# A change to a kernel

A Trainium2 kernel in raw Bass. Each change is traced through the code before it is run; then its result is given, and at the end why.

## The inputs

From the reference program:

~~~python
D_MODEL = 1024
BATCH = 1
SEQ = 1024
DEPTH = 2
DEC_BATCH = 8
DEC_SEQ = 8
PAST_LEN = 8192
PAGE_SIZE = 128
N_MIXERS = 2
N_RET_LAYERS = (DEPTH + 1) // 2
N_SSM_LAYERS = DEPTH // 2
RET_HEADS = 4
RET_DK = D_MODEL // RET_HEADS
RET_DV = 2 * RET_DK
RET_VW = RET_HEADS * RET_DV
RET_IN = 2 * RET_HEADS * RET_DK + 2 * RET_VW
SSM_DINNER = 2 * D_MODEL
SSM_HEADDIM = 64
SSM_HEADS = SSM_DINNER // SSM_HEADDIM
SSM_GROUPS = 8
SSM_DSTATE = 128
SSM_CONV = 4
SSM_CONVDIM = SSM_DINNER + 2 * SSM_GROUPS * SSM_DSTATE
SSM_IN = 2 * SSM_DINNER + 2 * SSM_GROUPS * SSM_DSTATE + SSM_HEADS
CHUNK = 128
ROPE_BASE = 10000.0
EPS = 1e-6
kernel_name = "retnet_mamba2_interleaved_decode_step"
_drawn_inputs = setup_inputs
def setup_inputs(seed: int = 0) -> dict:
    key = jax.random.key(seed)
    ks = jax.random.split(key, 24)
    nr, ns = N_RET_LAYERS, N_SSM_LAYERS
    f32 = jnp.float32
    dt0 = jnp.exp(jax.random.uniform(ks[17], (ns, SSM_HEADS), f32) * (math.log(0.1) - math.log(0.001)) + math.log(0.001))
    return {
        "x_prompt": jax.random.normal(ks[0], (BATCH, SEQ, D_MODEL), f32),
        "x_sample": jax.random.normal(ks[1], (DEC_BATCH, DEC_SEQ, D_MODEL), f32),
        "state_ret": 0.1 * jax.random.normal(ks[2], (nr, DEC_BATCH, RET_HEADS, RET_DK, RET_DV), f32),
        "state_ssm": 0.1 * jax.random.normal(ks[3], (ns, DEC_BATCH, SSM_HEADS, SSM_DSTATE, SSM_HEADDIM), f32),
        "state_conv": jax.random.normal(ks[4], (ns, DEC_BATCH, SSM_CONV - 1, SSM_CONVDIM), f32),
        "ret_norm": 1.0 + 0.02 * jax.random.normal(ks[5], (nr, D_MODEL), f32),
        "ret_w_in": jax.random.normal(ks[6], (nr, D_MODEL, RET_IN), f32) * D_MODEL ** -0.5,
        "ret_head_norm": 1.0 + 0.02 * jax.random.normal(ks[7], (nr, RET_VW), f32),
        "ret_w_out": jax.random.normal(ks[8], (nr, RET_VW, D_MODEL), f32) * RET_VW ** -0.5,
        "ssm_norm": 1.0 + 0.02 * jax.random.normal(ks[9], (ns, D_MODEL), f32),
        "ssm_w_in": jax.random.normal(ks[10], (ns, D_MODEL, SSM_IN), f32) * D_MODEL ** -0.5,
        "ssm_conv_w": jax.random.normal(ks[11], (ns, SSM_CONV, SSM_CONVDIM), f32) * SSM_CONV ** -0.5,
        "ssm_conv_b": 0.01 * jax.random.normal(ks[12], (ns, SSM_CONVDIM), f32),
        "ssm_dt_bias": dt0 + jnp.log(-jnp.expm1(-dt0)),
        "ssm_a_log": jnp.log(jax.random.uniform(ks[13], (ns, SSM_HEADS), f32, 1.0, 16.0)),
        "ssm_d": 1.0 + 0.02 * jax.random.normal(ks[14], (ns, SSM_HEADS), f32),
        "ssm_gate_norm": 1.0 + 0.02 * jax.random.normal(ks[15], (ns, SSM_DINNER), f32),
        "ssm_w_out": jax.random.normal(ks[16], (ns, SSM_DINNER, D_MODEL), f32) * SSM_DINNER ** -0.5,
        "final_norm": 1.0 + 0.02 * jax.random.normal(ks[18], (D_MODEL,), f32),
    }
def setup_inputs(seed=0):
    import zlib
    import numpy as np
    out = dict(_drawn_inputs(seed))
    spreads = {}
    factors = {'ret_head_norm': 3.385,
     'ssm_conv_b': 3.686,
     'ssm_d': 7.986,
     'ssm_gate_norm': 4.233,
     'final_norm': 2.895}
    for name, (base, spread) in spreads.items():
        noise = np.random.default_rng([zlib.crc32(name.encode()), seed]).standard_normal(out[name].shape)
        drawn = base * np.exp(spread * noise) if base else spread * noise
        out[name] = __import__('jax').numpy.asarray(drawn.astype(out[name].dtype))
    for name, factor in factors.items():
        out[name] = (out[name] * factor).astype(out[name].dtype)
    return out
~~~

## The kernel

This version passes the check below. Parts that the changes do not touch are left out, as marked.

~~~python
import numpy as np
import concourse.bass as bass
from concourse import mybir
from contextlib import ExitStack
F32 = mybir.dt.float32
F32R = mybir.dt.float32r
ALU = mybir.AluOpType
ACT = mybir.ActivationFunctionType
P = 128
D = 1024
SEQ = 1024
DB, DS = 8, 8
NS = DB * DS
# ... lines 14 to 17 left out
BANK = 512
NCH = SEQ // P
RH, RDK, RDV = 4, 256, 512
# ... lines 21 to 23 left out
SG, SHG, SDS, SHD = 8, 4, 128, 64
# ... lines 25 to 40 left out
    same = (t[:, None] // DS) == (t[None, :] // DS)
# ... lines 42 to 78 left out
def phase_input(nc, sb, ps, sem, A, xT):
    NT = (T + P - 1) // P
    with ExitStack() as ctx:
# ... lines 82 to 88 left out
        with nc.Block() as block:
# ... lines 90 to 111 left out
            def _(act):
                for t in range(NT):
# ... lines 114 to 116 left out
                    nc.scalar.activation(xT[:, :, P * t:P * t + r], src, ACT.Copy).then_inc(copied, 1)
class NormParts:
    pass
def norm_parts(nc, sb, ps, sem, ctx, tag, src, norm_dram, A, hi, lo, src_dram=None):
# ... lines 121 to 133 left out
    def low(tt, k, done):
        tt(lo[:, k, :], xn[:, k % XN, :], hi[:, k, :], ALU.subtract).then_inc(done, 1)
# ... lines 136 to 149 left out
    def roots_and_high(act, total):
# ... lines 151 to 156 left out
        for k in range(KD):
            act.wait_ge(normed, k + 1)
            nc.scalar.activation(hi[:, k, :], xn[:, k % XN, :], ACT.Copy).then_inc(hi_done, 1)
# ... lines 160 to 192 left out
def phase_project(nc, sb, ps, sem, tag, K, w, segments, hi, lo, out, A, resid=None, params=None, O=None,
# ... lines 194 to 197 left out
    with ExitStack() as ctx:
# ... lines 199 to 216 left out
        if norm:
            norm = norm_parts(nc, sb, ps, sem, ctx, *norm, A, hi, lo)
# ... lines 219 to 228 left out
        prods, halves = sem(tag + "prods"), sem(tag + "halves")
# ... lines 230 to 256 left out
        with nc.Block() as block:
            @block.sync
            def _(sp):
# ... lines 260 to 266 left out
                for i, ks in enumerate(parts):
                    sp.dma_start(raw[:, 0, ks, :], w_v[:, ks, 0:P]).then_inc(first_in[i], 16)
# ... lines 269 to 305 left out
            def _(act):
                def split(n, s, u):
                    act.wait_ge(raw_in[s], 16 * (u + s))
                    nc.scalar.activation(whi[:, s, :, :], raw[:, s, :, :], ACT.Copy).then_inc(hi_done, 1)
                if norm:
                    norm.squares(act)
                for i, ks in enumerate(parts):
                    dma_wait(act, first_in[i], 1)
                    nc.scalar.activation(whi[:, 0, ks, :], raw[:, 0, ks, :], ACT.Copy).then_inc(first_hi, 1)
# ... lines 315 to 322 left out
                def conv_in(n, s):
# ... lines 324 to 333 left out
                    nc.scalar.activation(xs[:, :, TAP - 1:], acc_ps[:, s, full, rest:TB].rearrange("p (b t) -> p b t", b=DB),
                                         ACT.Copy).then_inc(cin_in, 1)
# ... lines 336 to 344 left out
                def body(u, first, last, kind):
                    for s in range(2):
# ... lines 347 to 354 left out
                        if kind == "copy":
# ... lines 356 to 358 left out
                            nc.scalar.activation(res[:, s, :].rearrange("p (b t) -> p b t", b=BLK), src,
                                                 ACT.Copy).then_inc(res_done, 1)
                            act.wait_ge(res_done, n + 1)
                            act.sem_inc(ps_free, 1)
                        if kind == "rope":
                            if not first:
                                act.wait_ge(prods, 2 * u)
                                act.wait_ge(halves, 2 * u)
                            nc.scalar.activation(mid[:, s, m0:m0 + T].rearrange("p (b t) -> p b t", b=BLK), src,
                                                 ACT.Copy).then_inc(ps_free, 1)
# ... lines 369 to 374 left out
                if "conv" in kinds:
                    for i in range(CONVDIM // P // BT):
                        act.wait_ge(tails_turned, i + 1)
                        nc.scalar.activation(tail_rows[:, i * BT * P:(i + 1) * BT * P].rearrange("r (b n) -> r b n", b=BLK),
                                             acc_ps[0:CTAIL, i, :, :], ACT.Copy).then_inc(tails_taken, 1)
# ... lines 380 to 413 left out
            def _(pool):
                def body(u, first, last, kind):
# ... lines 416 to 421 left out
                    if kind == "conv":
                        for s in range(2):
# ... lines 424 to 426 left out
                            nc.gpsimd.tensor_copy(xs[:, :, 0:TAP - 1], params[:, bass.ds(m, 1), TAP + 1:CROWS].rearrange(
                                "p o (b t) -> p (o b) t", b=DB)).then_inc(pre_in, 1)
# ... lines 429 to 431 left out
                            nc.gpsimd.tensor_copy(tails[:, bass.ds(m, 1), TAP - 1:CTAIL].rearrange(
                                "p o (b t) -> p (o b) t", b=DB), xs[:, :, DS:]).then_inc(tails_out, 1)
# ... lines 434 to 443 left out
            def _(dve):
                def split(n, s):
                    dve.wait_ge(hi_done, n + 1)
                    nc.vector.tensor_tensor(wlo[:, s, :, :], raw[:, s, :, :], whi[:, s, :, :],
                                            ALU.subtract).then_inc(lo_done, 1)
                if norm:
                    norm.pairs(dve)
                for i, ks in enumerate(parts):
                    dve.wait_ge(first_hi, i + 1)
                    nc.vector.tensor_tensor(wlo[:, 0, ks, :], raw[:, 0, ks, :], whi[:, 0, ks, :],
                                            ALU.subtract).then_inc(first_lo, 1)
# ... lines 455 to 478 left out
                def body(u, first, last, kind):
# ... lines 480 to 511 left out
                    if kind == "rope":
# ... lines 513 to 516 left out
                        nc.vector.tensor_tensor(prod[:, 2, :], mid[:, 1, 0:T], sin[:, :], ALU.mult).then_inc(halves, 1)
                        nc.vector.tensor_tensor(prod[:, 3, :], mid[:, 1, 0:T], cos[:, :], ALU.mult).then_inc(halves, 1)
                        dve.wait_ge(halves, 2 * u + 2)
                        dve.wait_ge(prods, 2 * u + 1)
                        nc.vector.tensor_tensor(res[:, 0, :], prod[:, 0, :], prod[:, 2, :],
                                                ALU.subtract).then_inc(res_done, 1)
# ... lines 523 to 529 left out
def phase_retention(nc, sb, ps, sem, A, O, proj, ghi, glo):
    NV = RDV // P
    NK = RDK // P
    with ExitStack() as ctx:
        SL = 4
        qk = sb(ctx, "r_qk", [P, SL, 2 * NK, P], F32)
        vg = sb(ctx, "r_vg", [P, SL, 2 * NV, P], F32)
        qs, gs = sb(ctx, "r_qs", [P, NK, NS], F32), sb(ctx, "r_gs", [P, NV, NS], F32)
        kks, vvs = sb(ctx, "r_kks", [P, NK, 2, NS], F32), sb(ctx, "r_vvs", [P, NV, 2, NS], F32)
        S = sb(ctx, "r_S", [P, NK, RDV], F32)
        s_in = sb(ctx, "r_sin", [P, 2, NK, RDV], F32)
        s_out = sb(ctx, "r_sout", [P, NK, RDV], F32)
        kt = sb(ctx, "r_kt", [P, 2, RDK], F32)
        v = sb(ctx, "r_v", [P, 2, RDV], F32)
        kts = sb(ctx, "r_kts", [P, RDK], F32R)
# ... lines 545 to 551 stand in the diff
        scs = sb(ctx, "r_scs", [NS, NS], F32)
        crs = sb(ctx, "r_crs", [NS, RDV], F32)
        sq = sb(ctx, "r_sq", [P, NV, P], F32)
# ... lines 555 to 562 left out
        seqcol = sb(ctx, "r_seqcol", [P, DB], F32)
        ident = sb(ctx, "r_ident", [P, P], F32)
        ones = sb(ctx, "r_ones", [P, P], F32)
# ... lines 566 to 572 stand in the diff
        names = ("in0", "in1", "in2", "in3", "ins", "sin0", "sin1", "stored", "S_stored",
                 "k_t", "v_t", "sc_mm", "k_ev", "v_ev", "sc_ev", "q_dec", "q_own", "y_mm", "sq", "sq_half", "sq_sum",
                 "gated", "ss_mm",
                 "g_norm", "ln", "inv", "normed", "hi", "lo", "st_mm", "st_add", "sb_mm", "sb_add", "k_own", "halves", "cr_ev")
        q = {n: sem("r_" + n) for n in names}
        early, consts, passed, zeroed = sem("r_early"), sem("r_consts"), sem("r_passed"), sem("r_zeroed")
        OWN = NS // DB
# ... lines 580 to 583 left out
        def prep(h, c):
            return 9 * h + (2 if c == NCH else c if c < 2 else c + 1)
# ... lines 586 to 589 left out
        with nc.Block() as block:
# ... lines 591 to 642 left out
            def _(pe):
                dma_wait(pe, early, 3)
                def turn(n, sums, kT_in, vT_in):
# ... lines 646 to 652 left out
                    for k in range(NK):
                        last = nc.tensor.transpose(k_ps[:, k * P:(k + 1) * P], kT_in(k), ident[:, :])
                    last.then_inc(q["k_t"], 1)
                def scores(n, sums, qT_in, kT_in, r):
                    held(pe, q["k_ev"], n + 1 + B, passed)
                    held(pe, q["ln"], sums + B, passed)
                    for k in range(NK):
                        last = nc.tensor.matmul(sc_ps[0:r, 0:r], kT_in[:, k, :], qT_in[:, k, :],
                                                start=(k == 0), stop=(k == NK - 1))
                    last.then_inc(q["sc_mm"], 1)
                def turn_chunk(h, c, sums):
                    held(pe, *loaded(h, c), passed)
                    turn(prep(h, c), sums, lambda k: qk[:, c % SL, NK + k, :], lambda k: vg[:, c % SL, k, :])
                def squares(n, r, turned, scored):
                    pe.wait_ge(q["k_ev"], turned + B)
                    pe.wait_ge(q["sc_ev"], scored + B)
                    pe.wait_ge(q["sq_sum"], n + 1 + B)
                    pe.wait_ge(q["ln"], n + B)
                    nc.tensor.matmul(ss_ps[:, 0:r], ones[:, :], sq[:, 0, 0:r], start=True, stop=True
# ... lines 672 to 687 stand in the diff
                        s, n = c % 2, 9 * h + c
                        following = c + 1 < NCH or more
                        h1, c1 = after(h, c)
# ... lines 691 to 695 left out
                        pe.wait_ge(q["k_ev"], prep(h, c) + 1 + B)
                        pe.wait_ge(q["v_ev"], prep(h, c) + 1 + B)
                        pe.wait_ge(q["st_add"], 8 * h + c + B)
                        for k in range(NK):
# ... lines 700 to 702 left out
                        if c or not first:
                            turned = prep(h1, c1) + 1 if following else 9 * RH
                            squares(n - 1, P if c else NS, turned, turned - 1 if following else turned)
                        pe.wait_ge(q["sc_ev"], prep(h, c) + 1 + B)
# ... lines 707 to 709 left out
                        for p in range(NV):
                            cols = slice(p * P, (p + 1) * P)
# ... lines 712 to 717 left out
                        if following:
                            scores(prep(h1, c1), n, qk[:, c1 % SL, 0:NK, :], qk[:, c1 % SL, NK:2 * NK, :], P)
                        if c == 0:
                            held(pe, q["ins"], 96 * (h + 1) + B, passed)
                            turn(prep(h, NCH), n, lambda k: kks[:, k, :, :].rearrange("p a t -> p (a t)"),
                                 lambda k: vvs[:, k, :, :].rearrange("p a t -> p (a t)"))
                            scores(prep(h, NCH), n, qs, kks[:, :, 0, :], NS)
# ... lines 725 to 728 left out
                    for p in range(NV):
                        cols = slice(p * P, (p + 1) * P)
                        nc.tensor.matmul(y_ps[:, p, 0:NS], vs[:, cols], scs[:, :], start=True, stop=False)
                        if p == 0:
                            held(pe, q["cr_ev"], h + 1 + B, passed)
                        last = nc.tensor.matmul(y_ps[:, p, 0:NS], crs[:, cols], ident[0:NS, 0:NS], start=False, stop=True)
                    last.then_inc(q["y_mm"], 1)
                    turned = prep(h + 1, 0) + 1 if more else 9 * RH
                    squares(n - 1, P, turned, turned)
# ... lines 738 to 743 stand in the diff
                group(RH - 1, more=False)
                squares(9 * RH - 1, NS, 9 * RH, 9 * RH)
            @block.scalar
            def _(act):
                nc.scalar.preload_act_table_set("natural_log_exp_and_others")
                dma_wait(act, early, 3)
                def by_tokens(n, h, k_dst, v_dst, r, tail):
                    act.wait_ge(q["v_t"], n + 1 + B)
                    nc.scalar.activation(v_dst, v_ps[0:r, :], ACT.Copy).then_inc(q["v_ev"], 1)
                    held(act, q["k_t"], n + 1 + B, passed)
                    nc.scalar.activation(k_dst, k_ps[0:r, :], ACT.Copy,
                                         scale=rcol[0:r, bass.ds(h, 1), tail]).then_inc(q["k_ev"], 1)
                def prepare(h, c):
                    act.wait_ge(q["y_mm"], 9 * h + (c - 1 if c >= 2 else c - 2) + B)
                    by_tokens(prep(h, c), h, kt[:, c % 2, :], v[:, c % 2, :], P, 0)
                def samples_by_tokens(h):
                    n = prep(h, NCH)
                    act.wait_ge(q["v_t"], n + 1 + B)
                    nc.scalar.activation(vs[:, :], v_ps[0:NS, :], ACT.Copy)
                    nc.scalar.activation(vhi[:, :], v_ps[:, :], ACT.Copy).then_inc(q["v_ev"], 1)
# ... lines 764 to 766 left out
                    nc.scalar.activation(kts[:, :], k_ps[:, :], ACT.Copy, scale=scale).then_inc(q["k_ev"], 1)
# ... lines 768 to 775 left out
                def root(n, r):
                    act.wait_ge(q["ss_mm"], n + 1 + B)
                    act.wait_ge(q["normed"], n + B)
                    nc.scalar.activation(ri[:, 0:r], ss_ps[:, 0:r], ACT.Ln, bias=eps[:, 0:1],
                                         scale=4.0 / RDV).then_inc(q["ln"], 1)
                    act.wait_ge(q["ln"], n + 1 + B)
                    nc.scalar.activation(ri[:, 0:r], ri[:, 0:r], ACT.Exp, scale=-0.5).then_inc(q["inv"], 1)
                def high(n, h, t0, r):
                    held(act, q["normed"], n + 1 + B, passed)
                    nc.scalar.activation(ghi[:, bass.ds(h * NV, NV), t0:t0 + r], gf[:, :, 0:r],
                                         ACT.Copy).then_inc(q["hi"], 1)
# ... lines 787 to 791 left out
                def group(h, first=False, more=True):
                    for c in range(NCH):
                        n = 9 * h + c
                        if c == 1:
                            act.wait_ge(q["halves"], 2 * (h + 1) + B)
# ... lines 797 to 810 left out
                            high(n - 1, h - 1, SEQ, NS)
                        if c == 0:
                            act.wait_ge(q["y_mm"], n + B)
# ... lines 814 to 820 stand in the diff
                    act.dma_start(dst[bass.ds(h * RDK, RDK), :].rearrange("(k p) v -> p k v", p=P),
                                  S[:, :, :]).then_inc(q["S_stored"], 16)
                    store_sample(h, NCH - 1)
# ... lines 824 to 837 left out
            def _(pool):
# ... lines 839 to 842 left out
                def low(n, h, t0, r):
                    held(pool, q["hi"], n + 1 + B, passed)
                    nc.gpsimd.tensor_tensor(glo[:, bass.ds(h * NV, NV), t0:t0 + r], gf[:, :, 0:r],
                                            ghi[:, bass.ds(h * NV, NV), t0:t0 + r], ALU.subtract).then_inc(q["lo"], 1)
# ... lines 847 to 860 left out
                def group(h, first=False, more=True):
                    for c in range(NCH):
                        if c + 1 < NCH or more:
                            prepare(*after(h, c))
                        if c == 0:
                            held(pool, q["ins"], 96 * (h + 1) + B, passed)
                            held(pool, q["sb_mm"], 8 * h + B, passed)
                            step = NS + OWN
                            for k in range(NK):
                                nc.gpsimd.tensor_copy(
                                    qm[:, k, 0:(DB - 1) * step].rearrange("p (b t) -> p b t", t=step)[:, :, 0:OWN],
                                    qs[:, k, 0:NS - OWN].rearrange("p (b t) -> p b t", t=OWN))
                                last = nc.gpsimd.tensor_copy(qm[:, k, (DB - 1) * step:], qs[:, k, NS - OWN:])
# ... lines 874 to 876 left out
                        if c:
                            low(9 * h + c - 1, h, (c - 1) * P, P)
                        elif not first:
# ... lines 880 to 887 stand in the diff
                    group(h)
                group(RH - 1, more=False)
                low(9 * RH - 1, RH - 1, SEQ, NS)
            @block.vector
            def _(dve):
# ... lines 893 to 909 left out
                def sample_state(h, c):
# ... lines 911 to 913 left out
                    nc.vector.scalar_tensor_tensor(s_out[:, :, :], s_in[:, s, :, :], rcol[:, bass.ds(h, 1), 3],
                                                   sb_ps[:, :, :], ALU.mult, ALU.add).then_inc(q["sb_add"], 1)
                def group(h, first=False, more=True):
                    for c in range(NCH):
# ... lines 918 to 934 left out
                        gate(n, prep(h, c), gn[:, s, :, :], vg[:, c % SL, NV:2 * NV, :], P)
                        if following:
                            decay_scores(prep(h1, c1), h1, sc[:, c1 % 2, :], 0, P)
                        if c:
                            norm(n - 1, gn[:, 1 - s, :, :], P)
                        else:
# ... lines 941 to 947 stand in the diff
                    dve.wait_ge(q["normed"], 9 * h + NCH - 1 + B)
                    gate(9 * h + NCH, prep(h, NCH), gn[:, 0, :, 0:NS], gs[:, :, :], NS)
                    norm(9 * h + NCH - 1, gn[:, (NCH - 1) % 2, :, :], P)
                decay_scores(prep(0, 0), 0, sc[:, 0, :], 0, P)
# ... lines 952 to 957 left out
def phase_norm_steps(nc, sb, ps, sem, A, norm, norm_src, hi, lo, params, rows_dram, dt_tok, dtail, ncum, etot,
# ... lines 959 to 962 left out
    with ExitStack() as ctx:
# ... lines 964 to 983 left out
        norm = norm_parts(nc, sb, ps, sem, ctx, *norm, A, hi, lo, src_dram=norm_src)
        c_in, c_turned, c_taken = sem("d_c_in"), sem("d_c_turned"), sem("d_c_taken")
        loaded, cleared, hi_done, lo_done, mm, step, tr, trd, sums, done, stored = (
            sem("d_" + x) for x in ("loaded", "cleared", "hi", "lo", "mm", "step", "tr", "trd", "sums", "done", "stored"))
        with nc.Block() as block:
# ... lines 989 to 1010 left out
            def _(act):
# ... lines 1012 to 1014 left out
                nc.scalar.activation(whi[:, :, 0:H], raw[:, :, :], ACT.Copy).then_inc(hi_done, 1)
                nc.scalar.activation(nega[:, :], alog[:, :], ACT.Exp).then_inc(step, 1)
# ... lines 1017 to 1019 left out
                nc.scalar.activation(yv, acc[0:H, :, 0:TB], ACT.Identity, bias=bias[:, 0:1]).then_inc(step, 1)
                act.wait_ge(step, 2)
                nc.scalar.activation(e[:, :], y[:, :], ACT.Abs).then_inc(step, 1)
                act.wait_ge(step, 3)
                nc.scalar.activation(e[:, :], e[:, :], ACT.Exp, scale=-1.0).then_inc(step, 1)
                act.wait_ge(step, 4)
                nc.scalar.activation(e[:, :], e[:, :], ACT.Ln, bias=1.0).then_inc(step, 1)
                for i, bank in enumerate((acc[:, 3, :], tk[:, 0, :])):
# ... lines 1028 to 1030 left out
                    nc.scalar.activation(dst[:, :, 0:TAP + 1], src[:, :, 0:TAP + 1], ACT.Copy, scale=0.5).then_inc(c_taken, 1)
                    nc.scalar.activation(dst[:, :, TAP + 1:], src[:, :, TAP + 1:], ACT.Copy).then_inc(c_taken, 1)
                act.wait_ge(trd, 8)
                nc.scalar.activation(dtail[:, :, :], dtail[:, :, :], ACT.Exp).then_inc(step, 1)
                nc.scalar.activation(etot[:, :, :], t_ps[:, 0:NCH * H].rearrange("p (c h) -> p c h", h=H),
                                     ACT.Exp).then_inc(step, 1)
                nc.scalar.activation(ecum_s[:, :], cum[0:NS, NCH, :], ACT.Exp).then_inc(step, 1)
                act.wait_ge(sums, 4)
                nc.scalar.activation(etot_s[:, :, :], t_ps[:, 256:512].rearrange("p (b h) -> p b h", h=H),
                                     ACT.Exp).then_inc(step, 1)
            @block.vector
            def _(dve):
# ... lines 1043 to 1046 left out
                nc.vector.tensor_tensor(wlo[:, :, 0:H], raw[:, :, :], whi[:, :, 0:H], ALU.subtract).then_inc(lo_done, 1)
                norm.norms(dve)
                dve.wait_ge(step, 5)
# ... lines 1050 to 1058 left out
                nc.vector.tensor_tensor(lam[:, :, :], seqcol[:, :].unsqueeze(2).to_broadcast([NS, DB, H]),
                                        la[0:NS, NCH, :].unsqueeze(1).to_broadcast([NS, DB, H]), ALU.mult).then_inc(trd, 1)
# ... lines 1061 to 1069 left out
                nc.vector.tensor_tensor(dtail[0:NS, NCH, :], c_ps[0:NS, 320:320 + H],
                                        cum[0:NS, NCH, :], ALU.subtract).then_inc(trd, 1)
# ... lines 1072 to 1076 left out
                dve.wait_ge(step, 6)
# ... lines 1078 to 1081 left out
            def _(pe):
# ... lines 1083 to 1118 left out
                pe.wait_ge(step, 7)
                nc.tensor.matmul(t_ps[:, 256:512], ones[0:NS, :], lam[:, :, :], start=True, stop=True).then_inc(sums, 1)
def phase_ssd(nc, sb, ps, sem, A, O, proj, rows_dram, dt_tok, dtail, ncum, etot, ecum_s, etot_s, ghi, glo):
    W = SHG * SHD
    NX = W // P
    with ExitStack() as ctx:
# ... lines 1125 to 1128 left out
        cr = sb(ctx, "s_cr", [P, SL, SHG, P], F32)
        er = sb(ctx, "s_er", [P, 2, NX, P], F32)
        bcs = sb(ctx, "s_bcs", [P, 2, NS], F32)
        zxs = sb(ctx, "s_zxs", [P, 2, NX, NS], F32)
# ... lines 1133 to 1146 stand in the diff
        s_mid = sb(ctx, "s_smid", [P, SHG, SHD], F32)
        S_dec = sb(ctx, "s_Sdec", [P, SHG, SHD], F32)
        s_out = sb(ctx, "s_sout", [P, 2, SHG, SHD], F32)
# ... lines 1150 to 1156 left out
        seqcol = sb(ctx, "s_seqcol", [NS, DB], F32)
        t_ps = ps(ctx, "s_tps", [P, BANK])
        sc_ps = ps(ctx, "s_scps", [P, BANK])
        xy_ps = ps(ctx, "s_xyps", [P, 2, 2, NX, P])
        x_ps, y_ps = xy_ps[:, :, 0, :, :], xy_ps[:, :, 1, :, :]
        st_ps = ps(ctx, "s_stps", [P, BANK])
        cr_ps = ps(ctx, "s_crps", [P, BANK])
        sb_ps = ps(ctx, "s_sbps", [P, BANK])
        ss_ps = ps(ctx, "s_ssps", [P, BANK])
        names = ("in0", "in1", "in2", "in3", "ins", "sin0", "sin1", "stored0", "stored1", "S_stored", "turned", "tok", "v", "vt",
                 "sc_mm", "dif", "dec", "sc", "c_own", "y_mm", "er", "part", "yd", "gated", "sq", "ss_mm", "ln", "inv", "normed",
                 "hi", "lo", "st_mm", "st_dec", "st_add", "sb_mm", "s_mid", "sb_add", "b_own", "cr_ev")
        q = {n: sem("s_" + n) for n in names}
        early, consts, passed, zeroed = sem("s_early"), sem("s_consts"), sem("s_passed"), sem("s_zeroed")
        OWN = NS // DB
        zx_v = proj[0:2 * INNER, :].rearrange("(s r p) t -> p s r t", s=2, p=P)
        bc_v = proj[2 * INNER:2 * INNER + 2 * SG * SDS, :].rearrange("(s g p) t -> p s g t", s=2, p=P)
        def prep(g, c):
            return 9 * g + (2 if c == NCH else c if c < 2 else c + 1)
# ... lines 1176 to 1181 left out
        def padded(x, h):
            at = h * 3 * SHD - (h % 2) * SHD
            return x[:, at:at + P]
        with nc.Block() as block:
            @block.sync
            def _(sp):
                for n in names:
                    sp.sem_inc(q[n], B)
                def load(g, t0, n, bc_dst, zx_dst, cr_dst, s):
# ... lines 1191 to 1194 left out
                    sp.dma_start(cr_dst, src.unsqueeze(0).to_broadcast([P, SHG, n])).then_inc(s, 16)
# ... lines 1196 to 1202 left out
                def load_state(g, c, used):
# ... lines 1204 to 1206 left out
                    sp.dma_start(s_in[:, c % 2, :, :], src.rearrange("h n p -> n h p")).then_inc(q[f"sin{c % 2}"], 16)
# ... lines 1208 to 1236 left out
            def _(pe):
# ... lines 1238 to 1248 left out
                def turn_chunk(g, c):
                    pe.wait_ge(*loaded(g, c))
                    turn(prep(g, c), bc[:, c % SL, :, :], zx[:, c % SL, :, :, :], P)
# ... lines 1252 to 1257 left out
                    last.then_inc(q["ss_mm"], 1)
                def sample(g, c):
                    s = c % 2
# ... lines 1261 to 1267 stand in the diff
                def group(g, first=False, more=True):
                    for c in range(NCH):
                        following = c + 1 < NCH or more
# ... lines 1271 to 1274 left out
                        if c == 1:
                            held(pe, q["c_own"], g + 1 + B, passed)
                            held(pe, q["vt"], prep(g, NCH) + 1 + B, passed)
# ... lines 1278 to 1285 left out
                        pe.wait_ge(q["vt"], prep(g, c) + 1 + B)
                        pe.wait_ge(q["st_add"], 8 * g + c + B)
                        nc.tensor.matmul(st_ps[:, 0:W], tok[:, s, 0:P], vt[:, s, :, :].rearrange("p h n -> p (h n)"),
                                         start=True, stop=True).then_inc(q["st_mm"], 1)
                        pe.wait_ge(q["sc"], prep(g, c) + 1 + B)
                        pe.wait_ge(q["v"], prep(g, c) + 1 + B)
# ... lines 1292 to 1302 left out
                        if c == 0:
                            held(pe, q["ins"], 64 * (g + 1) + B, passed)
                            turn(prep(g, NCH), bcs, zxs, NS)
                            scores(prep(g, NCH), bcs, NS)
# ... lines 1307 to 1310 left out
                    for k in range(NX):
                        o = y_ps[:, 0, k, 0:2 * NS]
                        two = slice(2 * k, 2 * k + 2)
                        nc.tensor.matmul(o, vs[:, two, :].rearrange("p h n -> p (h n)"),
# ... lines 1315 to 1317 left out
                        last = nc.tensor.matmul(o, crs[:, two, :].rearrange("p h n -> p (h n)"),
                                                ident[0:NS, 0:NS].unsqueeze(1).to_broadcast([NS, 2, NS]),
                                                start=False, stop=True)
                    last.then_inc(q["y_mm"], 1)
                    squares(n - 1, P)
# ... lines 1323 to 1328 stand in the diff
                group(SG - 1, more=False)
                squares(9 * SG - 1, NS)
            @block.scalar
            def _(act):
                nc.scalar.preload_act_table_set("natural_log_exp_and_others")
                def by_tokens(n, dst, r, used, count):
                    held(act, q["turned"], n + 1 + B, passed)
                    held(act, q[used], count + B, passed)
                    nc.scalar.activation(dst, t_ps[0:r, 0:P + W], ACT.Copy).then_inc(q["tok"], 1)
                def decay(n, g, c, dst, r):
                    act.wait_ge(q["dif"], n + 1 + B)
                    nc.scalar.activation(dst[:, 0:DH, :], dst[:, 0:DH, :], ACT.Exp)
                    for h in range(DH, SHG):
                        last = nc.scalar.activation(dst[:, h, :], dst[:, h, :], ACT.Exp,
                                                    bias=ncum[0:r, c, bass.ds(g * SHG + h, 1)])
# ... lines 1344 to 1356 left out
                def root(n, r):
                    act.wait_ge(q["ss_mm"], n + 1 + B)
                    act.wait_ge(q["normed"], n + B)
                    nc.scalar.activation(ri[:, 0:r], ss_ps[:, 0:r], ACT.Ln, bias=eps[:, 0:1],
                                         scale=1.0 / W).then_inc(q["ln"], 1)
                    act.wait_ge(q["ln"], n + 1 + B)
                    nc.scalar.activation(ri[:, 0:r], ri[:, 0:r], ACT.Exp, scale=-0.5).then_inc(q["inv"], 1)
                def high(n, g, t0, r):
                    held(act, q["normed"], n + 1 + B, passed)
                    nc.scalar.activation(ghi[:, bass.ds(g * NX, NX), t0:t0 + r], gf[:, :, 0:r],
                                         ACT.Copy).then_inc(q["hi"], 1)
                def store_sample(g, c):
                    held(act, q["sb_add"], 8 * g + c + 1 + B, passed)
                    dst = O["ssm_sample"][0, c, bass.ds(g * SHG, SHG), :, :]
# ... lines 1371 to 1377 stand in the diff
                    decay(prep(g, c), g, c, dec[:, c % 2, :, :], P)
                    if c:
                        exp_sums(g, c)
                def group(g, first=False, more=True):
                    for c in range(NCH):
# ... lines 1383 to 1396 left out
                        if c == 0:
                            by_tokens(prep(g, NCH), toks[:, :], NS, "y_mm", 9 * g)
                            decay(prep(g, NCH), g, NCH, decs[:, :, :], NS)
                            act.wait_ge(q["tok"], prep(g, NCH) + 1 + B)
# ... lines 1401 to 1420 left out
            def _(pool):
                def values(n, src, v_dst, vt_dst, c, g, r):
                    held(pool, q["tok"], n + 1 + B, passed)
                    x = src[0:r, P:].rearrange("p (h n) -> p h n", h=SHG)
                    for dst, by, name in ((v_dst, dt_tok, "v"), (vt_dst, dtail, "vt")):
                        nc.gpsimd.tensor_tensor(dst, x, by[0:r, c, bass.ds(g * SHG, SHG)].unsqueeze(2).to_broadcast(
                            [r, SHG, SHD]), ALU.mult).then_inc(q[name], 1)
# ... lines 1428 to 1437 left out
                def low(n, g, t0, r):
                    held(pool, q["hi"], n + 1 + B, passed)
                    nc.gpsimd.tensor_tensor(glo[:, bass.ds(g * NX, NX), t0:t0 + r], gf[:, :, 0:r],
                                            ghi[:, bass.ds(g * NX, NX), t0:t0 + r], ALU.subtract).then_inc(q["lo"], 1)
                def group(g, first=False, more=True):
                    for c in range(NCH):
                        if c + 1 < NCH or more:
                            chunk(*after(g, c))
                        if c + 1 < NCH:
                            held(pool, q["st_add"], 8 * g + c + 1 + B, passed)
                            nc.gpsimd.tensor_tensor(S_dec[:, :, :], S[:, c % 2, :, :],
                                                    etot[:, c + 1, bass.ds(g * SHG, SHG)].unsqueeze(2).to_broadcast(
                                                        [P, SHG, SHD]), ALU.mult).then_inc(q["st_dec"], 1)
                        gate(9 * g + c, 9 * g + max(c - 1, 0), c % 2, zx[:, c % SL, 0, :, :], P)
                        if c == 0:
                            held(pool, q["ins"], 64 * (g + 1) + B, passed)
                            held(pool, q["y_mm"], 9 * g + B, passed)
                            step = NS + OWN
# ... lines 1456 to 1463 stand in the diff
                                                etot_s[:, c, bass.ds(g * SHG, SHG)].unsqueeze(2).to_broadcast(
                                                    [P, SHG, SHD]), ALU.mult).then_inc(q["s_mid"], 1)
                        if c:
                            low(9 * g + c - 1, g, (c - 1) * P, P)
                        elif not first:
# ... lines 1469 to 1478 stand in the diff
                    group(g)
                group(SG - 1, more=False)
                low(9 * SG - 1, SG - 1, SEQ, NS)
            @block.vector
            def _(dve):
                nc.vector.memset(eps[:, :], 4 * EPS).then_inc(consts, 16)
                dma_wait(dve, early, 2)
                def mask(g, c, sums, dst, lim, r):
                    for h in range(DH):
                        nc.vector.scalar_tensor_tensor(dst[:, h, :], sums[0:r, h, :], ncum[0:r, c, bass.ds(g * SHG + h, 1)],
                                                       lim, ALU.add, ALU.min)
                    nc.vector.tensor_tensor(dst[:, DH:SHG, :], sums[0:r, DH:SHG, :],
                                            lim.unsqueeze(1).to_broadcast([r, SHG - DH, r]), ALU.min).then_inc(q["dif"], 1)
# ... lines 1492 to 1585 left out
def phase_output(nc, sb, ps, sem, A, O, h_dram):
# ... lines 1587 to 1669 left out
def program(nc, A, O):
    with ExitStack() as top:
        def sb(ctx, name, shape, dt):
            return ctx.enter_context(nc.sbuf_tensor(name, shape, dt))
        def ps(ctx, name, shape):
            return ctx.enter_context(nc.psum_tensor(name, shape, F32))
# ... lines 1676 to 1693 left out
        with ExitStack() as c:
            hi, lo = sb(c, "xn1hi", [P, KD, T], F32R), sb(c, "xn1lo", [P, KD, T], F32R)
            with ExitStack() as c1:
                xT = sb(c1, "xT_sb", [P, KD, T], F32)
                phase_input(nc, sb, ps, sem, A, xT)
                phase_project(nc, sb, ps, sem, "p1", KD, A["ret_w_in"][0, :, :],
                              [(0, RT, "rope"), (RT, RT + INNER // P, "copy"), (RT + INNER // P, RIN // P, "gate")],
                              hi, lo, ret_dram, A, norm=("n1", xT, A["ret_norm"][0, :]), keep=(xT_dram, xT))
        with ExitStack() as c:
            ghi, glo = sb(c, "g1hi", [P, KI, T], F32R), sb(c, "g1lo", [P, KI, T], F32R)
            phase_retention(nc, sb, ps, sem, A, O, ret_dram, ghi, glo)
            phase_project(nc, sb, ps, sem, "p2", KI, A["ret_w_out"][0, :, :], [(0, KD, "resid")],
# ... lines 1706 to 1709 left out
        with ExitStack() as keep:
# ... lines 1711 to 1715 left out
            with ExitStack() as c:
                hi, lo = sb(c, "xn2hi", [P, KD, T], F32R), sb(c, "xn2lo", [P, KD, T], F32R)
                params = sb(c, "params", [P, CONVDIM // P, CROWS], F32)
                with ExitStack() as c1:
                    h1 = sb(c1, "h1_sb", [P, KD, T], F32)
                    phase_norm_steps(nc, sb, ps, sem, A, ("n2", h1, A["ssm_norm"][0, :]), h1_dram, hi, lo,
                                     params, rows_dram, *steps)
                phase_project(nc, sb, ps, sem, "p3", KD, A["ssm_w_in"][0, :, :],
                              [(0, KI, "gate"), (KI, KI + CONVDIM // P, "conv")], hi, lo, ssd_dram, A,
                              params=params, O=O)
            with ExitStack() as c:
                ghi, glo = sb(c, "g2hi", [P, KI, T], F32R), sb(c, "g2lo", [P, KI, T], F32R)
                phase_ssd(nc, sb, ps, sem, A, O, ssd_dram, rows_dram, *steps, ghi, glo)
                phase_project(nc, sb, ps, sem, "p4", KI, A["ssm_w_out"][0, :, :], [(0, KD, "resid")],
                              ghi, glo, h2_dram, A, resid=h1_dram)
        phase_output(nc, sb, ps, sem, A, O, h2_dram)
# ... lines 1732 to 1744 left out
~~~

## The check

Each version is built for the chip and then run in the instruction-level simulator with its race detector on. The run must end, and the outputs must be finite and agree with the reference within bounds. A version can fail by a data race, a semaphore race, a deadlock, NaN or inf, wrong values, a read of memory that it has not written, or a refusal by the build. The simulator fills memory that was never written with NaN and refuses most reads of bytes that still belong to an earlier tile.

## Change 1, to the kernel above

~~~diff
--- before.py
+++ after.py
@@ -545,7 +545,7 @@
         ktm = sb(ctx, "r_ktm", [P, 2, RDK], F32R)
         vs_ktf = sb(ctx, "r_vs_ktf", [P, RDV], F32)
         vs, ktf = vs_ktf[0:NS, :], vs_ktf[NS:P, 0:RDK]
-        vhi, vlo = sb(ctx, "r_vhi", [P, RDV], F32R), sb(ctx, "r_vlo", [NS, RDV], F32R)
+        vhi, vlo = sb(ctx, "r_vhi", [P, RDV], F32R), sb(ctx, "r_vlo", [P, RDV], F32R)
         qd = sb(ctx, "r_qd", [P, 2, NK, P], F32)
         qm = sb(ctx, "r_qm", [P, NK, DB * NS], F32)
         sc = sb(ctx, "r_sc", [P, 2, P], F32)
@@ -566,7 +566,7 @@
         misc = ps(ctx, "r_misc", [P, BANK])
         v_ps = ps(ctx, "r_vps", [P, BANK])
         y_ps = ps(ctx, "r_y", [P, NV, P])
-        cr_ps = ps(ctx, "r_cr", [NS, RDV])
+        cr_ps = ps(ctx, "r_cr", [P, RDV])
         st_ps = ps(ctx, "r_st", [P, NK, RDV])
         sb_ps = ps(ctx, "r_sb", [P, NK, RDV])
         k_ps, sc_ps, ss_ps = misc[:, 0:RDK], misc[:, RDK:RDK + P], misc[:, RDK + P:RDK + 2 * P]
@@ -672,16 +672,20 @@
                                      ).then_inc(q["ss_mm"], 1)
                 def sample(h, c):
                     s = c % 2
+                    qm_cols = qm[:, :, :].rearrange("p k t -> p (k t)")
                     pe.wait_ge(q[f"sin{s}"], 16 * (4 * h + c // 2 + 1) + B)
-                    for k in range(NK):
-                        nc.tensor.matmul(cr_ps[:, :], qm[:, k, c * NS:(c + 1) * NS], s_in[:, s, k, :],
-                                         start=(c == 0 and k == 0), stop=(c == NCH - 1 and k == NK - 1))
+                    ks = range(NK) if c < NCH - 1 else range(NK)[::-1]
+                    for k in ks:
+                        at = (k * DB + c) * NS
+                        cols = qm_cols[:, at:min(at + P, NK * DB * NS)]
+                        nc.tensor.matmul(cr_ps[0:cols.shape[1], :], cols, s_in[:, s, k, :],
+                                         start=(c == 0 and k == 0), stop=(c == NCH - 1 and k == 0))
                     pe.wait_ge(q["k_own"], 8 * h + c + 1 + B)
                     pe.wait_ge(q["sb_add"], 8 * h + c + B)
                     for k in range(NK):
                         cols = slice(k * P, (k + 1) * P)
                         nc.tensor.matmul(sb_ps[:, k, :], ktm[:, s, cols], vhi[:, :], start=True, stop=False)
-                        last = nc.tensor.matmul(sb_ps[:, k, :], ktm[0:NS, s, cols], vlo[:, :], start=False, stop=True)
+                        last = nc.tensor.matmul(sb_ps[:, k, :], ktm[:, s, cols], vlo[:, :], start=False, stop=True)
                     last.then_inc(q["sb_mm"], 1)
                 def group(h, first=False, more=True):
                     for c in range(NCH):
@@ -738,6 +742,7 @@
                 turn_chunk(0, 0, -1)
                 scores(prep(0, 0), 0, qk[:, 0, 0:NK, :], qk[:, 0, NK:2 * NK, :], P)
                 dma_wait(pe, consts, 5)
+                pe.wait_ge(zeroed, 2)
                 group(0, first=True)
                 with pe.Fori(1, RH - 1) as h:
                     group(h)
@@ -814,7 +819,7 @@
                             samples_by_tokens(h)
                     n = 9 * h + NCH
                     held(act, q["sb_mm"], 8 * h + NCH + B, passed)
-                    nc.scalar.activation(crs[:, :], cr_ps[:, :], ACT.Copy,
+                    nc.scalar.activation(crs[:, :], cr_ps[0:NS, :], ACT.Copy,
                                          scale=rcol[0:NS, bass.ds(h, 1), 4]).then_inc(q["cr_ev"], 1)
                     held(act, q["st_add"], 8 * h + NCH + B, passed)
                     dst = O["ret_prompt"][0, 0, :, :, :].rearrange("h k v -> (h k) v")
@@ -880,8 +885,10 @@
                             low(9 * h - 1, h - 1, SEQ, NS)
                     add_squares(9 * h + NCH, NS)
                     low(9 * h + NCH - 1, h, SEQ - P, P)
+                nc.gpsimd.memset(vlo[NS:P, :].bitcast(F32), 0.0).then_inc(zeroed, 1)
+                pool.wait_ge(zeroed, 1)
                 nc.gpsimd.memset(qm[:, :, :], 0.0).then_inc(zeroed, 1)
-                pool.wait_ge(zeroed, 1)
+                pool.wait_ge(zeroed, 2)
                 prepare(0, 0)
                 group(0, first=True)
                 with pool.Fori(1, RH - 1) as h:
@@ -941,7 +948,7 @@
                             decay_scores(prep(h, NCH), h, scs[:, :], P, NS)
                             dve.wait_ge(q["k_ev"], prep(h, NCH) + 1 + B)
                             dve.wait_ge(q["v_ev"], prep(h, NCH) + 1 + B)
-                            nc.vector.tensor_tensor(vlo[:, :], vs[:, :], vhi[0:NS, :], ALU.subtract).then_inc(q["halves"], 1)
+                            nc.vector.tensor_tensor(vlo[0:NS, :], vs[:, :], vhi[0:NS, :], ALU.subtract).then_inc(q["halves"], 1)
                             nc.vector.tensor_tensor(kts[NS:P, :], ktf, kts[NS:P, :],
                                                     ALU.subtract).then_inc(q["halves"], 1)
                     sample_state(h, NCH - 1)
@@ -1133,14 +1140,14 @@
         crws = sb(ctx, "s_crws", [P, SHG, NS], F32)
         tok = sb(ctx, "s_tok", [P, 2, P + W], F32)
         toks = sb(ctx, "s_toks", [NS, P + W], F32)
-        bm = sb(ctx, "s_bm", [NS, 2, P], F32)
+        bm = sb(ctx, "s_bm", [P, 2, P], F32)
         v = sb(ctx, "s_v", [P, 2, SHG * 3 * SHD], F32)
         vt = sb(ctx, "s_vt", [P, 2, SHG, SHD], F32)
-        vs, vts = sb(ctx, "s_vs", [NS, SHG, SHD], F32), sb(ctx, "s_vts", [NS, SHG, SHD], F32)
+        vs, vts = sb(ctx, "s_vs", [NS, SHG, SHD], F32), sb(ctx, "s_vts", [P, SHG, SHD], F32)
         dec = sb(ctx, "s_dec", [P, 2, SHG, P], F32)
         decs = sb(ctx, "s_decs", [NS, SHG, NS], F32)
         yc = sb(ctx, "s_yc", [P, NX, P], F32)
-        cm = sb(ctx, "s_cm", [P, DB * NS], F32)
+        cm = sb(ctx, "s_cm", [P, DB * NS + NS], F32)
         crs = sb(ctx, "s_crs", [NS, SHG, SHD], F32)
         S = sb(ctx, "s_S", [P, 2, SHG, SHD], F32)
         s_in = sb(ctx, "s_sin", [P, 2, SHG, SHD], F32)
@@ -1261,7 +1268,7 @@
                     held(pe, q[f"sin{s}"], 16 * (4 * g + c // 2 + 1) + B, passed)
                     held(pe, q["b_own"], 8 * g + c + 1 + B, passed)
                     held(pe, q["sb_add"], 8 * g + c + B, passed)
-                    nc.tensor.matmul(cr_ps[0:NS, 0:W], cm[:, c * NS:(c + 1) * NS], s_in[:, s, :, :].rearrange("p h n -> p (h n)"),
+                    nc.tensor.matmul(cr_ps[:, 0:W], cm[:, c * NS:c * NS + P], s_in[:, s, :, :].rearrange("p h n -> p (h n)"),
                                      start=(c == 0), stop=(c == NCH - 1))
                     nc.tensor.matmul(sb_ps[:, 0:W], bm[:, s, :], vts[:, :, :].rearrange("p h n -> p (h n)"),
                                      start=True, stop=True).then_inc(q["sb_mm"], 1)
@@ -1323,6 +1330,7 @@
                 turn_chunk(0, 0)
                 scores(prep(0, 0), bc[:, 0, :, :], P)
                 dma_wait(pe, consts, 7)
+                pe.wait_ge(zeroed, 5)
                 group(0, first=True)
                 with pe.Fori(1, SG - 1) as g:
                     group(g)
@@ -1371,7 +1379,7 @@
                     act.dma_start(dst.rearrange("h n p -> n h p"), s_out[:, c % 2, :, :]).then_inc(q[f"stored{c % 2}"], 16)
                 def own(g, c):
                     act.wait_ge(q["sb_mm"], 8 * g + c - 1 + B)
-                    nc.scalar.activation(bm[:, c % 2, :], toks[:, 0:P], ACT.Copy,
+                    nc.scalar.activation(bm[0:NS, c % 2, :], toks[:, 0:P], ACT.Copy,
                                          scale=seqcol[:, c:c + 1]).then_inc(q["b_own"], 1)
                 def prepare(g, c):
                     by_tokens(prep(g, c), tok[:, c % 2, :], P, "st_mm", 8 * g + c - 1)
@@ -1456,8 +1464,8 @@
                             nc.gpsimd.tensor_copy(
                                 cm[:, 0:(DB - 1) * step].rearrange("p (b t) -> p b t", t=step)[:, :, 0:OWN],
                                 bcs[:, 1, 0:NS - OWN].rearrange("p (b t) -> p b t", t=OWN))
-                            nc.gpsimd.tensor_copy(cm[:, (DB - 1) * step:], bcs[:, 1, NS - OWN:]).then_inc(q["c_own"], 1)
-                            values(prep(g, NCH), toks, vs[:, :, :], vts[:, :, :], NCH, g, NS)
+                            nc.gpsimd.tensor_copy(cm[:, (DB - 1) * step:DB * NS], bcs[:, 1, NS - OWN:]).then_inc(q["c_own"], 1)
+                            values(prep(g, NCH), toks, vs[:, :, :], vts[0:NS, :, :], NCH, g, NS)
                         held(pool, q[f"sin{c % 2}"], 16 * (4 * g + c // 2 + 1) + B, passed)
                         held(pool, q["sb_add"], 8 * g + c + B, passed)
                         nc.gpsimd.tensor_tensor(s_mid[:, :, :], s_in[:, c % 2, :, :],
@@ -1469,10 +1477,13 @@
                             low(9 * g - 1, g - 1, SEQ, NS)
                     gate(9 * g + NCH, 9 * g + NCH - 1, 2, zxs[:, 0, :, :], NS)
                     low(9 * g + NCH - 1, g, SEQ - P, P)
+                nc.gpsimd.memset(bm[NS:P, :, :], 0.0).then_inc(zeroed, 1)
+                nc.gpsimd.memset(vts[NS:P, :, :], 0.0).then_inc(zeroed, 1)
+                pool.wait_ge(zeroed, 2)
                 nc.gpsimd.memset(cm[:, :], 0.0).then_inc(zeroed, 1)
                 for s in range(2):
                     nc.gpsimd.memset(v[:, s, :], 0.0).then_inc(zeroed, 1)
-                pool.wait_ge(zeroed, 3)
+                pool.wait_ge(zeroed, 5)
                 chunk(0, 0)
                 group(0, first=True)
                 with pool.Fori(1, SG - 1) as g:
~~~

### Trace

1. The diff in its own order.
 - `r_vlo` grows from NS=64 to 128 partitions.
 - `r_cr` grows from 64 to 128 partitions.
 - Retention `sample`: `qm` is viewed flat, windows are up to 128 columns, the k order is reversed at c=7, and the `vlo` matmul contracts over 128 rows.
 - PE gains `wait_ge(zeroed, 2)`.
 - The `crs` copy reads `cr_ps[0:NS, :]`.
 - Pool gains a memset of `vlo[NS:P]` and a wait; its final count goes from 1 to 2.
 - DVE writes `vlo[0:NS]`.
 - SSD: `bm` and `vts` grow to 128 partitions, and `cm` to 576 columns.
 - SSD `sample`: the `cr_ps` matmul has 128 output partitions, and the `sb_ps` matmul contracts over 128 rows.
 - PE gains `wait_ge(zeroed, 5)`.
 - ACT writes `bm[0:NS]`.
 - Pool bounds its last `cm` copy and writes `vts[0:NS]`.
 - Two more Pool memsets; the count goes from 3 to 5.

2. Retention windows. `qm` is [128, 2, 512], so flat it has 1024 columns.
 - c=0: k=0 gives at=0, 0:128; k=1 gives at=512, 512:640.
 - c=3: 192:320 and 704:832.
 - c=6, k=1: at=14*64=896, 896:1024.
 - c=7: `ks` is 1, 0. k=1 has at=960, 960:1024, 64 columns, output `cr_ps[0:64]`. k=0 has at=448, 448:576, 128 columns.
 The first 64 columns of each window are exactly the old block `qm[:, k, c*NS:(c+1)*NS]`. Output rows 0:64 are therefore the same sum, with the order changed only at c=7. Rows 64:128 collect extra products that nobody printed reads. The values are unchanged.

3. Do the start and stop flags still bracket the group? start is true at c=0, k=0, which comes first because c=0 uses the forward order, and that write covers all 128 partitions. The Trainium skill's PSUM page states that `first_mm` clears the bank over the quadrants written; here that is all four. Every later write finds its bits set. stop is true at c=7, k=0, which is issued last and spans all 128 rows. The narrower k=1 write lies inside. The group is well formed.

4. Could the wider window read `qm` while Pool rewrites it, or before it is written? Columns 0:1024 are all memset under `zeroed`. Pool's copies at c=0 follow `held(pool, q["sb_mm"], 8 * h + B, passed)`, which requires all eight samples of group h-1; each `sb_mm` increment sits after its `cr_ps` matmuls on PE, and matmuls complete in program order. The wait for `q_own` is in omitted lines. The printed `last = nc.gpsimd.tensor_copy(...)` is the final copy for k=1, so one completion stands for both halves, and the old code already read both k halves at c=0. The memset itself now also has `pe.wait_ge(zeroed, 2)` before `group(0, first=True)`.

5. Who writes `vlo` rows 64:128? `nc.gpsimd.memset(vlo[NS:P, :].bitcast(F32), 0.0)`, 4-byte to 4-byte, in SBUF, starting at partition 64. PE waits for `zeroed` 2 before the first group. DVE writes only `vlo[0:NS]`, disjoint rows, with operands [64,512] starting at partition 0 on all three. Nothing later touches rows 64:128, so the zeros stay through all heads.

6. Does the extra contraction alter `sb_ps`? `ktm[:, s, cols]` was already read over 128 rows against `vhi[:, :]`, so rows 64:128 are written and finite. Times zero they add zero. Rows 0:64 give the old product. Zero is exactly representable, so the bitcast write carries no rounding problem in value; whether the builder inspects the producer dtype of an F32R operand is not shown by any line.

7. The `zeroed` arithmetic in retention: it starts at 0, Pool increments to 1, waits for 1, increments to 2, waits for 2. All increments come from Pool in sequence, and the only printed waits are 1, 2 on Pool and 2 on PE. Neither memset waits on PE, so PE cannot form a cycle with them. No printed increment follows 2.

8. `cr_ps` as [128,512] F32 still takes one bank: misc 1, v 1, y 1, cr 1, st 2, sb 2, total 8. ACT reads rows 0:64 after `sb_mm` 8h+8. PE then waits for `cr_ev` h+1 before the `crs` matmuls, hence before the next group's start. Bank access between ACT and PE stays ordered, including the new quadrants.

9. SSD `cm`: width 512+64=576. Windows: c=0 is 0:128, c=4 is 256:384, c=7 is 448:576, in bounds. step=72, (DB-1)*step=504, and `cm[:, 504:512]` has 8 columns, matching `bcs[:, 1, 56:64]`. Had the slice stayed open it would have been 72 wide; the `DB * NS` bound closes that. Columns 512:576 come from the memset of `cm[:, :]`. Only rows 0:64 of the product matter.

10. SSD `cm` rewrites: Pool holds for `y_mm` 9g. The last `y_mm` of group g-1 follows the `crs` matmuls, which depend on the finished `cr_ps`, so every wider read has ended. `c_own` is waited on by PE at c=1. The start at c=0 is 128 rows wide, and all eight matmuls have the same width. The `cr_ps` tensor was already 128 partitions; its evacuation line is omitted and unchanged.

11. SSD `bm` and `vts`: rows 64:128 of both slots are memset, so 0*0 is added. ACT writes `bm[0:NS, c % 2, :]` from `toks` (64 rows) with `seqcol` (64 rows). `values` writes `vts[0:NS]` with r=64, shapes agree. Both operands have 128 partitions in the matmul. The memset rows are disjoint from later writes, and PE reads only after `zeroed` 5.

12. The SSD count: two memsets give 2, Pool waits for 2, then cm 3, v slot 0 4, v slot 1 5, and waits for 5. The PE threshold is the final value, from the same single engine. Pool's memsets precede `chunk(0, 0)` and need nothing from PE. Banks: t, sc, xy 2, st, cr, sb, ss = 8.

13. Space: partition growth costs no bytes per partition, since a narrower tensor already reserves them on all 128. Only `cm` grows, by 256 bytes. The full SSD total cannot be formed from the printed lines.

14. Weighing: all new rows are initialised and fenced, every window is in bounds, and the sums in the used rows are preserved. The riskiest new access is PE's read of `vlo[64:128]`, closed by `pe.wait_ge(zeroed, 2)`. The residual doubts are the F32R producer of that memset and the 256 added bytes. The forecast is a pass.

Verdict before the run: it passes the check (chance of passing: 86 in 100).

### Result

The version passed the check. It also gave the right result on a Trainium2 chip.

## Why change 1 passed

A near version failed with a data race:

~~~text
RaceCondition: Serialization hazard (Pool instruction with Q7 core 0 writing SBUF partitions 64-79 then Pool instruction with Q7 core 4 writing SBUF partitions 64-79): the earlier instruction is Pool instruction #26 and engine Pool is only synchronized with Pool instructions through #25 when the current instruction issues; two Q7 cores both reading, or both writing, the same 16 SBUF partitions at the same time can corrupt data and hang the Pool engine (seen on trn2 hardware). Make the Pool engine wait for the earlier instruction's completion before it issues the current one.
Earlier instruction:
[cut]
~~~

From that version to this one:

~~~diff
--- before.py
+++ after.py
@@ -675,9 +675,10 @@
                     qm_cols = qm[:, :, :].rearrange("p k t -> p (k t)")
                     pe.wait_ge(q[f"sin{s}"], 16 * (4 * h + c // 2 + 1) + B)
-                    for k in range(NK):
+                    ks = range(NK) if c < NCH - 1 else range(NK)[::-1]
+                    for k in ks:
                         at = (k * DB + c) * NS
                         cols = qm_cols[:, at:min(at + P, NK * DB * NS)]
                         nc.tensor.matmul(cr_ps[0:cols.shape[1], :], cols, s_in[:, s, k, :],
-                                         start=(c == 0 and k == 0), stop=(c == NCH - 1 and k == NK - 1))
+                                         start=(c == 0 and k == 0), stop=(c == NCH - 1 and k == 0))
                     pe.wait_ge(q["k_own"], 8 * h + c + 1 + B)
                     pe.wait_ge(q["sb_add"], 8 * h + c + B)
@@ -886,4 +887,5 @@
                     low(9 * h + NCH - 1, h, SEQ - P, P)
                 nc.gpsimd.memset(vlo[NS:P, :].bitcast(F32), 0.0).then_inc(zeroed, 1)
+                pool.wait_ge(zeroed, 1)
                 nc.gpsimd.memset(qm[:, :, :], 0.0).then_inc(zeroed, 1)
                 pool.wait_ge(zeroed, 2)
@@ -1478,4 +1480,5 @@
                 nc.gpsimd.memset(bm[NS:P, :, :], 0.0).then_inc(zeroed, 1)
                 nc.gpsimd.memset(vts[NS:P, :, :], 0.0).then_inc(zeroed, 1)
+                pool.wait_ge(zeroed, 2)
                 nc.gpsimd.memset(cm[:, :], 0.0).then_inc(zeroed, 1)
                 for s in range(2):
~~~

The easiest place to break was the pair of Pool memsets in retention. `memset(vlo[NS:P, :].bitcast(F32), 0.0)` starts at partition 64, so Q7 core 0 writes partitions 64-79. `memset(qm[:, :, :], 0.0)` starts at partition 0, so core 4 writes partitions 64-79. The bytes differ but the 16 partitions are the same.

The GPSIMD page says consecutive Pool instructions are no barrier between cores. The deciding rule, that two cores both writing the same 16 partitions at once can corrupt data and hang Pool, comes from the message.

Here `pool.wait_ge(zeroed, 1)` between the two memsets waits for the first one's completion. The near version lacked it and was reported with core 0, then core 4, on 64-79. The message names no tensors; the pair is likely `vlo` and `qm`, whose phase runs first.

SSD has the same shape: `bm` and `vts` both start at 64, so their cores agree, and `cm` starts at 0. `pool.wait_ge(zeroed, 2)` fences it. The near version lacked that wait too; that site alone was not run. The reordered `ks` cannot cause a Pool report, and its separate effect was not run.

The trace in hindsight. Steps 7 and 12 decided it only in part: they count the added waits ("increments to 1, waits for 1"; "Pool waits for 2") but never say what they prevent. No step maps Q7 cores to partitions.

Step 14 is false in "The riskiest new access is PE's read of `vlo[64:128]`": the riskiest is Pool's memset from partition 64 followed by one from 0, closed by `pool.wait_ge(zeroed, 1)`. The windows, counts and bank totals recount correctly.

Step 10 rests on the left-out wait before the SSD `crs` copy, and step 6 on left-out writers of `ktm`. The pass settles step 6's doubt about the F32R memset and step 13's about 256 bytes.

To carry over. When a change adds a Pool instruction starting at a nonzero partition next to one starting at 0, map Q7 cores from each operand's start and look for a completion wait between them, even when the tensors are disjoint.
